# A change to a kernel

A Trainium2 kernel in Tile for eight cores. Each change is traced through the code before it is run; then its result is given, and at the end why.

## The inputs

From the reference program:

~~~python
D_MODEL = 1024
BATCH = 1
SEQ = 512
DEPTH = 2
GRID_W = 64
CTX_LEN = 256
HEAD_DIM = 64
MIX_HALF = D_MODEL // 2
N_MOD = 9
D_FF = ((8 * D_MODEL // 3 + 127) // 128) * 128
EPS = 1e-6
ROPE_THETA = 10000.0
NEG = -1e30
N_EVEN = (DEPTH + 1) // 2
N_ODD = DEPTH // 2
A_HEADS = MIX_HALF // HEAD_DIM
A_KV_HEADS = A_HEADS // 4
WINDOW = 128
A_BLOCK = 128
A_W = A_HEADS * HEAD_DIM
A_KV = A_KV_HEADS * HEAD_DIM
B_GROUPS = MIX_HALF // HEAD_DIM
B_CHUNK = 128
B_W = B_GROUPS * HEAD_DIM
EVEN_SPLIT = [A_W, A_W + A_KV, A_W + 2 * A_KV, A_W + 2 * A_KV + B_W]
EVEN_IN = A_W + 2 * A_KV + 2 * B_W
EVEN_MIX = A_W + B_W
POOL_WINDOWS = (2, 4, 8, 16)
C_GROUPS = len(POOL_WINDOWS)
C_W = MIX_HALF
C_GROUP_W = C_W // C_GROUPS
D_HEADS = MIX_HALF // HEAD_DIM
D_W = D_HEADS * HEAD_DIM
NA_ROWS = 8
NA_COLS = 16
ODD_SPLIT = [C_W, C_W + D_W, C_W + 2 * D_W]
ODD_IN = C_W + 3 * D_W
ODD_MIX = C_W + D_W
kernel_name = 'hybrid_dit_prefix_trunk'
_drawn_inputs = setup_float32
def setup_float32(seed: int = 0) -> dict:
    key = jax.random.key(0)
    ks = jax.random.split(key, 24)
    f32 = jnp.float32
    def nrm(k, shape, sd):
        return jax.random.normal(k, shape, f32) * sd
    d = D_MODEL
    return {
        'x': nrm(ks[0], (BATCH, SEQ, d), 1.0),
        'c': nrm(ks[1], (BATCH, d), 1.0),
        'ctx': nrm(ks[2], (BATCH, CTX_LEN, d), 1.0),
        'c_ctx': nrm(ks[3], (d,), 1.0),
        'ada_w': nrm(ks[4], (DEPTH, d, N_MOD * d), 0.5 * d ** -0.5),
        'ada_b': nrm(ks[5], (DEPTH, N_MOD * d), 0.02),
        'norm_g': 1.0 + nrm(ks[6], (DEPTH, 3, d), 0.05),
        'ffn_w_gu': nrm(ks[7], (DEPTH, 2, d, 2 * D_FF), d ** -0.5),
        'ffn_w_down': nrm(ks[8], (DEPTH, 2, D_FF, d), D_FF ** -0.5),
        'ev_w_in': nrm(ks[9], (N_EVEN, d, EVEN_IN), d ** -0.5),
        'ev_w_out': nrm(ks[10], (N_EVEN, EVEN_MIX, d), EVEN_MIX ** -0.5),
        'a_q_gain': 1.0 + nrm(ks[11], (N_EVEN, HEAD_DIM), 0.05),
        'a_k_gain': 1.0 + nrm(ks[12], (N_EVEN, HEAD_DIM), 0.05),
        'a_sink': nrm(ks[13], (N_EVEN, A_HEADS), 0.5),
        'b_v_gain': 1.0 + nrm(ks[14], (N_EVEN, B_W), 0.05),
        'b_ws': nrm(ks[15], (N_EVEN, B_GROUPS, B_CHUNK, B_CHUNK), B_CHUNK ** -0.5),
        'b_bias': 1.0 + nrm(ks[16], (N_EVEN, B_GROUPS, B_CHUNK), 0.1),
        'od_w_in': nrm(ks[17], (N_ODD, d, ODD_IN), d ** -0.5),
        'od_w_out': nrm(ks[18], (N_ODD, ODD_MIX, d), ODD_MIX ** -0.5),
        'c_w_pool': nrm(ks[19], (N_ODD, C_GROUPS, C_GROUP_W, C_GROUP_W), C_GROUP_W ** -0.5),
        'c_scale': 1.0 + nrm(ks[20], (N_ODD, C_W), 0.1),
        'd_q_gain': 1.0 + nrm(ks[21], (N_ODD, HEAD_DIM), 0.05),
        'd_k_gain': 1.0 + nrm(ks[22], (N_ODD, HEAD_DIM), 0.05),
        'd_rpb': nrm(ks[23], (N_ODD, D_HEADS, 2 * NA_ROWS - 1, 2 * NA_COLS - 1), 0.5),
    }
def setup_float32(seed=0):
    import zlib
    import numpy as np
    out = dict(_drawn_inputs(seed))
    spreads = {}
    factors = {'ctx': 3.138,
     'a_q_gain': 8.0,
     'a_k_gain': 8.0,
     'a_sink': 8.0,
     'b_v_gain': 8.0,
     'b_bias': 3.708,
     'c_scale': 3.056,
     'd_q_gain': 8.0,
     'd_k_gain': 8.0,
     'd_rpb': 8.0}
    for name, (base, spread) in spreads.items():
        noise = np.random.default_rng([zlib.crc32(name.encode()), seed]).standard_normal(out[name].shape)
        drawn = base * np.exp(spread * noise) if base else spread * noise
        out[name] = jnp.asarray(drawn.astype(out[name].dtype))
    for name, factor in factors.items():
        out[name] = (out[name] * factor).astype(out[name].dtype)
    return out
def setup_inputs():
    return {k: jnp.asarray(v).astype(jnp.bfloat16) for k, v in setup_float32(0).items()}
~~~

## The kernel

This version passes the check below. Parts that the changes do not touch are left out, as marked.

~~~python
import numpy as np
import ml_dtypes
from concourse import mybir
import concourse.bass as bass
from concourse.masks import make_identity
BF = mybir.dt.bfloat16
F32 = mybir.dt.float32
I32 = mybir.dt.int32
AF = mybir.ActivationFunctionType
OP = mybir.AluOpType
AX = mybir.AxisListType
ALL = ("core_a", "core_b", "hbm")
GROUPS = [list(range(8))]
EPS = 1e-6
GELU_C = 0.7978845608028654
def input_shard_spec():
    return {
        "ffn_w_down": (None, None, ALL, None),
        "b_v_gain": (None, ALL),
        "b_ws": (None, ALL, None, None),
        "b_bias": (None, ALL, None),
        "a_sink": (None, ALL),
        "c_w_pool": (None, ("core_a", "core_b"), "hbm", None),
        "c_scale": (None, ("core_a", "core_b")),
        "d_rpb": (None, ALL, None, None),
    }
def _rope_tables():
    t = np.arange(512)
    m = 16
    inv = 1.0 / (10000.0 ** (np.arange(m, dtype=np.float32) / m))
    ar = (t // 64).astype(np.float32)[:, None] * inv[None]
    ac = (t % 64).astype(np.float32)[:, None] * inv[None]
    cosv = np.concatenate([np.cos(ar), np.cos(ar), np.cos(ac), np.cos(ac)], 1)
    sinv = np.concatenate([-np.sin(ar), np.sin(ar), -np.sin(ac), np.sin(ac)], 1)
    both = np.stack([cosv, sinv], 1).reshape(4, 128, 2, 64).transpose(1, 2, 0, 3)
    return np.ascontiguousarray(both).astype(np.float32)
def _window_masks():
    i = np.arange(128)[:, None]
    j = np.arange(128)[None, :]
    prev = np.where(j >= i, 0.0, -1e30)
    nxt = np.where(j <= i, 0.0, -1e30)
    return np.stack([prev, nxt], 1).astype(ml_dtypes.bfloat16)
def _col_mask():
    c = np.arange(64)
    qs = np.clip(c - 8, 0, 48)
    kc = np.arange(64)[None, :]
    ok = (kc >= qs[:, None]) & (kc < qs[:, None] + 16)
    m = np.where(ok, 0.0, -1e30).astype(np.float32)
    return np.concatenate([m, m], 0).astype(ml_dtypes.bfloat16)
def _pool_mats():
    t = np.arange(512)
    out = np.zeros((4, 512, 512), np.float32)
    for g, w in enumerate((2, 4, 8, 16)):
        lo = np.clip(t - w // 2, 0, 512)
        hi = np.clip(t + w - w // 2, 0, 512)
        for q in range(512):
            out[g, lo[q]:hi[q], q] = 1.0 / (hi[q] - lo[q])
            out[g, q, q] -= 1.0
    out = out.reshape(4, 4, 128, 512).transpose(0, 2, 1, 3)
    return np.ascontiguousarray(out).astype(ml_dtypes.bfloat16)
LN2 = float(np.log(2.0))
C_, P_, Q_ = (0, 0, 32), (1, 32, 32), (2, 64, 32)
FFN_AT = ("start", "g0", "g1", "g2", "part", "d3", "d7")
class K:
    def __init__(self, tc, ins, outs):
        self.tc, self.nc, self.ins, self.out = tc, tc.nc, ins, outs[0]
    def run(self):
        tc = self.tc
        with (
            tc.sbuf_pool(name="cst", bufs=1) as self.cst,
            tc.sbuf_pool(name="wts", bufs=1) as self.wts,
            tc.sbuf_pool(name="wk", bufs=2) as self.wk,
            tc.sbuf_pool(name="xc", bufs=1) as self.xc,
            tc.psum_pool(name="psA", bufs=4) as self.psA,
            tc.psum_pool(name="psB", bufs=2) as self.psB,
            tc.manual_schedule(),
        ):
            self.body()
    def ps(self):
        return self.psA.tile([128, 512], F32, name="ps", tag="ps")
    def warm(self, t, n):
        for _ in range(n):
            self.nc.tensor.matmul(t[:, 0:512], self.ident[:], self.ident[:].unsqueeze(1).to_broadcast([128, 4, 128]),
                                  start=True, stop=True, skip_group_check=True)
        return t
    def big(self):
        return self.psB.tile([128, 1024], F32, name="big", tag="big")
    def load(self, out, in_):
        return self.nc.sync.dma_start(out=out, in_=in_)
    def dep(self, a, b):
        self.tc.add_manual_dep(a.ins, b.ins.name,
                               mybir.DependencyInfo(mybir.DependencyClass.Sync, mybir.DependencyReason.DATA), reason="pace")
    def wload(self, out, in_):
        d = self.nc.sync.dma_start(out=out, in_=in_)
        if len(self.wq) >= self.pace:
            self.dep(d, self.wq[-self.pace])
        self.wq.append(d)
        return d
    def rsqrt(self, v, n, tag):
        nc, wk = self.nc, self.wk
        V = nc.vector
        new = lambda s: wk.tile([128, n], F32, name="rq", tag=tag + s)
        y, t, u, w, o = [new(c) for c in "ytuwo"]
        nc.scalar.activation(y[:], v.bitcast(I32), AF.Exp, scale=-0.5 * LN2 / 2 ** 23, bias=self.seedb[:])
        V.scalar_tensor_tensor(t[:], y[:], 1 / 0.375 ** 2, y[:], OP.mult, OP.mult)
        V.tensor_tensor(u[:], t[:], v, OP.mult)
        V.scalar_tensor_tensor(w[:], u[:], -10.0 / 3, u[:], OP.add, OP.mult)
        V.scalar_tensor_tensor(o[:], w[:], 5.0, y[:], OP.add, OP.mult)
        return o
    def rsqrt_few(self, src, n, tag, scale, eps=EPS):
        v = self.wk.tile([128, n], F32, name="rv", tag=tag + "v")
        self.nc.gpsimd.tensor_scalar(v[:], src, scale, eps, OP.mult, OP.add)
        o = self.wk.tile([128, n], F32, name="ro", tag=tag + "o")
        self.nc.gpsimd.tensor_tensor(o[:], v[:], self.mhalf[:, 0:n], OP.pow)
        return o
    def setup(self):
        nc, cst, ins = self.nc, self.cst, self.ins
        cc = cst.tile([16, 128], BF, name="cc")
        nc.scalar.preload_act_table(AF.Exp)
        self.load(cc[0:8], ins["c"][0].rearrange("(k p) -> k p", p=128))
        self.load(cc[8:16], ins["c_ctx"][:].rearrange("(k p) -> k p", p=128))
        self.pid = pid = nc.sync.partition_id()
        apid = nc.scalar.partition_id()
        self.hin = hin = cst.tile([96, 1024], BF, name="hin")
        nc.scalar.dma_start(out=hin[0:32], in_=ins["ctx"][0].rearrange("(b q i) f -> q b i f", b=2, q=8)[bass.ds(apid, 1)].rearrange("o b i f -> (o b) i f"))
        nc.scalar.dma_start(out=hin[32:96], in_=ins["x"][0].rearrange("(b q i) f -> q b i f", b=4, q=8)[bass.ds(apid, 1)].rearrange("o b i f -> (o b) i f"))
        self.load_ada(0, [0])
        self.gin = gin = cst.tile([48, 128], BF, name="gin")
        nc.scalar.dma_start(out=gin[:], in_=ins["norm_g"].rearrange("l j (k p) -> (l j k) p", p=128))
        self.ident = cst.tile([128, 128], BF, name="ident")
        make_identity(nc, self.ident[:])
        self.seedb = cst.tile([128, 1], F32, name="seedb")
        nc.vector.memset(self.seedb[:], float(0.5 * LN2 * (127 - 0.043) + np.log(0.375)))
        self.ones_n = cst.tile([128, 128], BF, name="ones_n")
        nc.vector.memset(self.ones_n[:], 1.0 / 1024)
        self.one2 = cst.tile([1, 2], BF, name="one2")
        nc.vector.memset(self.one2[:], 1.0)
        self.mhalf = cst.tile([128, 4], F32, name="mhalf")
        nc.vector.memset(self.mhalf[:], -0.5)
        self.one1 = cst.tile([1, 128], BF, name="one1")
        nc.vector.memset(self.one1[:], 1.0)
        self.epsr = cst.tile([1, 2, 96], BF, name="epsr")
        hi = float(np.float32(EPS).astype(ml_dtypes.bfloat16))
        for i, e in enumerate((hi, EPS - hi)):
            nc.vector.memset(self.epsr[:, i], e)
        self.flip = cst.tile([128, 128], BF, name="flip")
        nc.gpsimd.memset(self.flip[:], 0.0)
        nc.gpsimd.affine_select(out=self.flip[:], in_=self.flip[:], compare_op=OP.not_equal, fill=1.0, base=-127,
                                pattern=[[1, 128]], channel_multiplier=1)
        th = cst.tile([16, 128], F32, name="th")
        nc.scalar.activation(th[:], cc[:], AF.Tanh, scale=0.5)
        nc.vector.tensor_scalar(th[:], th[:], 0.5, 0.5, OP.mult, OP.add)
        s2 = cst.tile([16, 128], BF, name="s2")
        nc.vector.tensor_tensor(s2[:], th[:], cc[:], OP.mult)
        pb = self.ps()[:].bitcast(BF)
        nc.tensor.transpose(pb[:, 0:16], s2[:], self.ident[0:16, 0:16])
        self.sc = cst.tile([128, 16], BF, name="sc")
        nc.vector.tensor_copy(self.sc[:], pb[:, 0:16])
    def setup_h(self):
        nc, cst = self.nc, self.cst
        self.h = cst.tile([128, 8, 96], F32, name="h")
        self.sq0 = self.wk.tile([128, 8, 96], BF, name="sq0", tag="sq0", bufs=1)
# ... lines 163 to 172 left out
        self.gT = cst.tile([128, 48], F32, name="gT")
        nc.vector.tensor_copy(self.gT[:], pb[:, 0:48])
    def load_ada(self, l, gs):
        ins = self.ins
        for g in gs:
            w = 256 if g < 4 else 128
            t = self.wk.tile([128, 8, 256], BF, name="awt", tag="awt", bufs=5)
            c0 = 2048 * g
            for k in (0, 4):
                self.wload(t[:, k:k + 4, 0:w], ins["ada_w"][l].rearrange("(k p) f -> p k f", p=128)[:, k:k + 4, bass.ds(self.pid * w + c0, w)])
            b = self.wk.tile([1, 256], BF, name="abt", tag="abt", bufs=5)
            self.load(b[:, 0:w], ins["ada_b"][l:l + 1, bass.ds(self.pid * w + c0, w)])
            self.awt[l, g] = t
            self.ab[l, g] = b
    def mods(self, l, gs, nm):
        for _ in self.mods_in(l, gs, nm):
            pass
        self.mods_send(nm)
    def mods_in(self, l, gs, nm):
        nc = self.nc
        n = sum(4 if g < 4 else 2 for g in gs)
        mine = self.cst.tile([128, n], F32, name="mm" + nm)
# ... lines 195 to 211 left out
    def mods_send(self, nm):
        l, gs, offs, mine = self.mod_src[nm]
        n = sum(4 if g < 4 else 2 for g in gs)
        every = self.cst.tile([128, 8, n], F32, name="me" + nm)
        with self.tc.collective(replica_groups=GROUPS, shared_outs=[every[:]], sems=1, stream="M") as cc:
            i = cc.remote_dma_broadcast_einops(every[:], mine[:], remote_sem=cc.sems[0], repeat="R p f -> S p R f")
            cc.wait_inc(cc.sems[0], i, acquire=[every[:]])
        self.mod_src[nm] = (l, gs, offs, every)
    def mods_use(self, nm):
        nc = self.nc
        l, gs, offs, every = self.mod_src[nm]
        for g in gs:
            for v in ([2 * g, 2 * g + 1] if g < 4 else [8]):
                mv = self.cst.tile([128, 8, 2], F32, name="mv%s_%d" % (nm, v))
                if g < 4:
                    src = every[:, 4 * (v % 2):4 * (v % 2) + 4, offs[g]:offs[g] + 4].rearrange("p r (a s) -> p r a s", s=2)
                    dst = mv[:].rearrange("p (r a) s -> p r a s", a=2)
                else:
                    src, dst = every[:, :, offs[g]:offs[g] + 2], mv[:]
                j = v % 3
                sub = v // 3
                if j == 1:
                    gs_ = self.gT[:, (l * 3 + sub) * 8:(l * 3 + sub) * 8 + 8]
                    if g < 4:
                        gs_ = gs_.rearrange("p (r a) -> p r a", a=2).unsqueeze(3).to_broadcast([128, 4, 2, 2])
                    else:
                        gs_ = gs_.unsqueeze(2).to_broadcast([128, 8, 2])
                    nc.vector.scalar_tensor_tensor(dst, src, 1.0, gs_, OP.add, OP.mult)
                elif j == 2 and sub != 1:
                    nc.vector.tensor_scalar(dst, src, 0.25, None, OP.mult)
                else:
                    nc.vector.tensor_copy(dst, src)
                self.E[l, v] = mv
    def mv(self, l, v, mb):
        s = 1 if mb[0] == 0 else 0
        return self.E[l, v][:, :, s:s + 1]
    def block(self, ags=(), a2as=(), more=()):
        outs = []
        self.sem = {}
        for sub, mb in ags:
            m, c0, n = mb
            shape = [128, 8, 8, n] if sub != 1 else [128, n // 16, 8, 128]
            za = self.za[m] = self.xc.tile(shape, BF, name="za", tag="za%d" % m)
            self.sem["g", m] = len(outs)
            outs.append(za[:])
        for mb in a2as:
            m, c0, n = mb
            for hh in range(2):
                got = self.got[m, hh] = self.xc.tile([128, 8, 4, n], BF, name="got", tag="got%d_%d" % (m, hh))
                self.send[m, hh] = self.xc.tile([128, 8, 4, n], BF, name="send", tag="send%d_%d" % (m, hh))
                self.sem["a", m, hh] = len(outs)
                outs.append(got[:])
        for key, t in more:
            self.sem[key] = len(outs)
            outs.append(t)
        return self.tc.collective(replica_groups=GROUPS, shared_outs=outs, sems=len(outs), stream="S")
# ... lines 268 to 280 left out
    def a2a_send(self, cc, mb, hh):
        m, c0, n = mb
        got, send = self.got[m, hh], self.send[m, hh]
        sem = cc.sems[self.sem["a", m, hh]]
        i = cc.remote_dma_broadcast_einops(got[:].rearrange("p r k t -> p r (k t)"), send[:].rearrange("p r k t -> p r (k t)"),
                                           remote_sem=sem, rearrange="R p S f -> S p R f")
        cc.wait_inc(sem, i, acquire=[got[:]])
    def n_sq(self, mb, hh):
        m, c0, n = mb
        if hh == 0:
            self.sq[m] = self.wk.tile([128, 8, 32], BF, name="sq", tag="sq", bufs=3)
        k = slice(4 * hh, 4 * hh + 4)
        self.nc.scalar.activation(self.sq[m][:, k, :], self.h[:, k, c0:c0 + n], AF.Square)
    def n_ha(self, l, sub, mb):
        m, c0, n = mb
        ha = self.ha[m] = self.wk.tile([128, 8, 32], F32, name="ha", tag="ha", bufs=3)
        self.nc.gpsimd.tensor_tensor(ha[:], self.h[:, :, c0:c0 + n], self.mv(l, 3 * sub + 1, mb).to_broadcast([128, 8, n]), OP.mult)
    def eps_in(self, p, n):
        for i in range(2):
            self.nc.tensor.matmul(p[:, 0:n], self.one1[:], self.epsr[:, i, 0:n], start=(i == 0), stop=False)
    def n_ss(self, mb, big=False, hot=0):
        nc = self.nc
        m, c0, n = mb
        p = self.warm(self.big() if big else self.ps(), hot)
        self.eps_in(p, n)
        for k in range(8):
            nc.tensor.matmul(p[:, 0:n], self.ones_n[:], self.sq[m][:, k, :], start=False, stop=(k == 7))
        self.ssp[m] = p
    def n_rs(self, mb):
        m, c0, n = mb
        self.rs[m] = self.rsqrt(self.ssp[m][:, 0:n], 32, "n")
    def n_z(self, l, sub, mb):
# ... lines 313 to 316 left out
        if sub != 1:
            z = self.wk.tile([128, 8, n], BF, name="z", tag="z%d" % m, bufs=1)
            nc.vector.tensor_tensor(z[:], ha[:], self.mv(l, 3 * sub, mb).to_broadcast([128, 8, n]), OP.add)
        else:
            z = self.wk.tile([128, n // 16, 8, 16], BF, name="z", tag="z%d" % m, bufs=1)
# ... lines 322 to 324 left out
    def tree(self, mb, hh):
        nc, wk = self.nc, self.wk
        m, c0, n = mb
        w = 4 * n
        g = self.got[m, hh][:].rearrange("p r k t -> p r (k t)")
        a = wk.tile([128, 4, w], BF, name="ra", tag="ra")
        nc.vector.tensor_tensor(a[:], g[:, 0:4], g[:, 4:8], OP.add)
        b = wk.tile([128, 2, w], BF, name="rb", tag="rb")
        nc.vector.tensor_tensor(b[:], a[:, 0:2], a[:, 2:4], OP.add)
        c = wk.tile([128, 4, n], F32, name="rc", tag="rc")
        nc.vector.tensor_tensor(c[:].rearrange("p k t -> p (k t)"), b[:, 0], b[:, 1], OP.add)
        return c
    def reduce(self, mb, hh):
        m, c0, n = mb
        c = self.tree(mb, hh)
        hs = self.h[:, 4 * hh:4 * hh + 4, c0:c0 + n]
        self.nc.vector.tensor_tensor(hs, hs, c[:], OP.add)
    def R_pe(self, mb, norm=True, hs=(0, 1)):
        m, c0, n = mb
        for hh in hs:
            g = self.got[m, hh]
            p = self.ps()
            for r in range(8):
                self.nc.tensor.matmul(p[:, 0:4 * n], self.ident[:], g[:, r].rearrange("p k t -> p (k t)"), start=(r == 0), stop=(r == 7))
            hs_ = self.h[:, 4 * hh:4 * hh + 4, c0:c0 + n]
            self.nc.vector.tensor_tensor(hs_, hs_, p[:, 0:4 * n].rearrange("p (k t) -> p k t", t=n), OP.add)
            if norm:
                self.n_sq(mb, hh)
    def R(self, mb, norm=True, hs=(0, 1)):
        for hh in hs:
            self.reduce(mb, hh)
            if norm:
                self.n_sq(mb, hh)
    def N(self, l, sub, mb):
        self.n_ha(l, sub, mb)
        self.n_ss(mb)
        self.N2(l, sub, mb)
    def N2(self, l, sub, mb):
        self.n_rs(mb)
        self.n_z(l, sub, mb)
        self.ag_send(self.cc, sub, mb)
    def load_gu(self, l, f):
        i = 2 * l + f
        wg = self.wts.tile([128, 8, 704], BF, name="wg%d" % i, tag="wg", bufs=3)
        src = self.ins["ffn_w_gu"][l, f].rearrange("(k p) f -> p k f", p=128)
        for k in (0, 4):
            for u in range(2):
                self.wload(wg[:, k:k + 4, 352 * u:352 * u + 352], src[:, k:k + 4, bass.ds(self.pid * 352 + 2816 * u, 352)])
        self.Wg[l, f] = wg
    def load_down(self, l, f, after=None):
        i = 2 * l + f
        wd = self.wts.tile([128, 3, 1024], BF, name="wd%d" % i, tag="wd", bufs=3)
        d = self.ins["ffn_w_down"][l, f]
        w = self.wload(wd[:, 0, :], d[0:128])
        if after is not None:
            self.dep(w, after)
        self.wload(wd[:, 1, :], d[128:256])
        self.wload(wd[0:96, 2, :], d[256:352])
        self.Wd[l, f] = wd
# ... lines 384 to 396 left out
    def ffn(self, l, f, mb, hooks=None, ags=(), late=False, inside=False, hot=0):
        nc, wk = self.nc, self.wk
        m, c0, n = mb
        T = 8 * n
        hooks = hooks or {}
        assert all(k in FFN_AT for k in hooks)
        def at(pt):
            for fn in hooks.get(pt, ()):
                fn()
        zall = self.za[m]
        wg = self.Wg[l, f]
        act = [wk.tile([128, 256], BF, name="act", tag="act%d" % i) for i in range(3)]
        def up():
            at("start")
            for mt in range(3):
# ... lines 412 to 417 left out
                e = wk.tile([128, 256], F32, name="eg", tag="eg")
# ... lines 419 to 425 left out
            def part(d, mts):
                for mt in mts:
                    if mt == 0 and (d % 2 == 0 or d == 7):
                        pt = self.ps()
                        ps[d] = pt[:, 0:T]
                        if d < 6:
                            ps[d + 1] = pt[:, T:2 * T]
                    mm = 128 if mt < 2 else 96
                    nc.tensor.matmul(ps[d], wd[0:mm, mt, 128 * d:128 * d + 128], act[mt][0:mm],
                                     start=(mt == 0 and (d % 2 == 0 or d == 7)), stop=(mt == 2), skip_group_check=True)
# ... lines 436 to 457 left out
    def attn_S(self, b, keys, mask):
        nc, wk = self.nc, self.wk
# ... lines 460 to 481 left out
        w = o
        if self.sink is not None:
            nc.tensor.matmul(s[:, o:o + 1], self.one1[:], self.sink[:], start=True, stop=True, skip_group_check=True)
            w = o + 1
        nm = wk.tile([128, 1], F32, name="nmax", tag="nmax", bufs=4)
        nc.vector.tensor_reduce(nm[:], s[:, 0:w], AX.X, OP.max, negate=True)
        pr = wk.tile([128, 776], BF, name="prob", tag="prob", bufs=3)
        sm = wk.tile([128, 1], F32, name="psum", tag="psum", bufs=4)
        nc.scalar.activation(pr[:, 0:w], s[:, 0:w], AF.Exp, bias=nm[:], accum_out=sm[:])
        return pr, sm
    def attn_T(self, st, nk, hot=0):
        nc, wk = self.nc, self.wk
        pr, sm = st
        ptb = self.warm(self.ps(), hot)[:].bitcast(BF)
        for j in range(nk):
            nc.tensor.transpose(ptb[:, 128 * j:128 * j + 128], pr[:, 128 * j:128 * j + 128], self.ident[:])
        pT = wk.tile([128, 768], BF, name="probT", tag="probT", bufs=3)
        w = 128 * (nk // 2) if nk == 6 else 0
        if w:
            nc.vector.tensor_copy(pT[:, 0:w], ptb[:, 0:w])
        nc.scalar.copy(pT[:, w:128 * nk], ptb[:, w:128 * nk])
        rc = wk.tile([128, 1], F32, name="prec", tag="prec", bufs=4)
        nc.vector.reciprocal(rc[:], sm[:])
        return pT, rc
    def attn_V(self, st, keys, out):
        nc = self.nc
        pT, rc = st
        o = self.ps()
        for j, kb in enumerate(keys):
            nc.tensor.matmul(o[:, 0:64], pT[:, 128 * j:128 * j + 128], self.v[kb], start=(j == 0), stop=(j == len(keys) - 1))
        nc.vector.tensor_scalar(out, o[:, 0:64], rc[:], None, OP.mult)
    def attn(self, todo, hot=(0, 0)):
        n = len(todo)
        st, tt = {}, {}
        def S(i):
            st[i] = self.attn_S(*todo[i][:3])
        def T(i):
            tt[i] = self.attn_T(st[i], len(todo[i][1]), hot[min(i, 1)])
        def V(i):
            self.attn_V(tt[i], todo[i][1], todo[i][3])
        for i in range(n + 2):
            if i < n:
                S(i)
            if 0 <= i - 2 < n:
                V(i - 2)
            if 0 <= i - 1 < n:
                T(i - 1)
            yield
    def out_proj(self, l, mb, mixT, wo):
        nc = self.nc
        for d in range(8):
            p = self.ps()
            nc.tensor.matmul(p[:, 0:256], wo[:, 128 * d:128 * d + 128], mixT[:], start=True, stop=True)
            self.copy_out(l, 1, mb, d, p, d % 2)
            if d % 4 == 3:
                self.a2a_send(self.cc, mb, d // 4)
    def heads_T(self, mb, qr, need_q=True, hot=0):
        nc = self.nc
        m = mb[0]
        pb = self.warm(self.ps(), hot)[:].bitcast(BF)
        for a in ((1, 0) if need_q else (1,)):
            for j in range(2):
                o = 256 * a + 128 * j
                nc.tensor.transpose(pb[0:64, o:o + 128], qr[:, j, a], self.ident[:])
        k = self.kTm[m] = self.xc.tile([64, 256], BF, name="kT", tag="kT%d" % m)
        nc.scalar.copy(k[:], pb[0:64, 256:512])
        if need_q:
            q = self.xc.tile([64, 256], BF, name="qT", tag="qT%d" % m)
            nc.vector.tensor_copy(q[:], pb[0:64, 0:256])
        for j in range(2):
            self.kT[2 * m + j] = k[:, 128 * j:128 * j + 128]
            if need_q:
                self.qT[2 * m + j] = q[:, 128 * j:128 * j + 128]
    def load_even(self):
        nc, cst, ins, pid = self.nc, self.cst, self.ins, self.pid
        w = ins["ev_w_in"][0].rearrange("(k p) f -> p k f", p=128)
        self.wev = self.wts.tile([128, 8, 320], BF, name="wev", tag="wmix")
# ... lines 559 to 561 left out
        self.gb = cst.tile([128, 3, 64], BF, name="gb")
# ... lines 563 to 565 left out
        self.snk = cst.tile([1, 1], BF, name="snk")
        self.load(self.snk[:], ins["a_sink"][0:1])
        self.bia = cst.tile([128, 1], BF, name="bia")
        self.load(self.bia[:], ins["b_bias"][0].rearrange("o i -> i o"))
        self.wsn = cst.tile([128, 128], BF, name="wsn")
        self.load(self.wsn[:], ins["b_ws"][0, 0])
        self.wmask = cst.tile([128, 2, 128], BF, name="wmask")
        self.load(self.wmask[:], nc.inline_tensor(_window_masks(), name="wmask_c")[:])
        self.rope = cst.tile([128, 2, 4, 64], F32, name="rope")
        self.wload(self.rope[:], nc.inline_tensor(_rope_tables(), name="rope_c")[:])
        self.woe = self.wts.tile([128, 1024], BF, name="woe", tag="wo", bufs=2)
        self.wload(self.woe[0:64], ins["ev_w_out"][0, bass.ds(pid * 64, 64)])
        self.wload(self.woe[64:128], ins["ev_w_out"][0, bass.ds(pid * 64 + 512, 64)])
    def setup_even(self):
        nc, cst = self.nc, self.cst
        gb, rope = self.gb, self.rope
        V = nc.vector
        self.gq = cst.tile([128, 2, 64], F32, name="gq")
        V.tensor_scalar(self.gq[:, 0], gb[:, 0], 0.125, None, OP.mult)
        V.tensor_copy(self.gq[:, 1], gb[:, 1])
        self.gv = cst.tile([128, 64], F32, name="gv")
        V.tensor_copy(self.gv[:], gb[:, 2])
        self.gbias = cst.tile([128, 1], F32, name="gbias")
        V.tensor_scalar(self.gbias[:], self.bia[:], 0.5, None, OP.mult)
        pb = self.ps()[:].bitcast(BF)
        nc.tensor.transpose(pb[:, 0:128], self.wsn[:], self.ident[:])
        self.wsT = cst.tile([128, 128], BF, name="wsT")
        nc.scalar.mul(self.wsT[:], pb[:, 0:128], 0.5)
    def setup_rope(self):
        nc, cst, rope = self.nc, self.cst, self.rope
        V = nc.vector
        self.ropeC = cst.tile([128, 4, 2, 64], F32, name="ropeC")
        self.ropeS = cst.tile([128, 4, 2, 64], F32, name="ropeS")
        gsw = cst.tile([128, 2, 64], F32, name="gsw")
        g4 = self.gq[:].rearrange("p q (a b i) -> p (q a) b i", a=2, b=2)
        s4 = gsw[:].rearrange("p q (a b i) -> p (q a) b i", a=2, b=2)
        for b in range(2):
            V.tensor_copy(s4[:, :, b], g4[:, :, 1 - b])
        for out, i, g in ((self.ropeC, 0, self.gq), (self.ropeS, 1, gsw)):
            V.tensor_tensor(out[:], rope[:, i].unsqueeze(2).to_broadcast([128, 4, 2, 64]),
                            g[:].unsqueeze(1).to_broadcast([128, 4, 2, 64]), OP.mult)
    def even_part(self, mb, hot=0):
        nc, xc, wk = self.nc, self.xc, self.wk
        V = nc.vector
        m = mb[0]
        z = self.za[m]
        pt = self.big()
        p = pt[:].rearrange("p (j f) -> p j f", j=2)
        for j in range(2):
            for k in range(8):
                nc.tensor.matmul(p[:, j, 0:320], z[:, j, k], self.wev[:, k, :], start=(k == 0), stop=(k == 7))
            yield
        qk4 = p[:, :, 0:128].rearrange("p j (a d) -> p j a d", a=2)
        sq = wk.tile([128, 2, 2, 64], F32, name="sq2", tag="qsq")
        nc.scalar.activation(sq[:], qk4, AF.Square)
        uv = wk.tile([128, 2, 2, 64], F32, name="uv", tag="uv", bufs=3)
        nc.scalar.copy(uv[:].rearrange("p j a d -> p j (a d)"), p[:, :, 192:320])
        v = xc.tile([128, 2, 64], BF, name="v", tag="v%d" % m)
        nc.scalar.copy(v[:], p[:, :, 128:192])
        self.v[2 * m], self.v[2 * m + 1] = v[:, 0], v[:, 1]
        rp = wk.tile([128, 2, 128], F32, name="rp", tag="rp")
        ss = wk.tile([128, 4], F32, name="ss2", tag="qss")
        sums = lambda: V.tensor_reduce(ss[:], sq[:].rearrange("p j a d -> p (j a) d"), AX.X, OP.add)
        if m:
            x0 = 2 * m - 2
            fl = lambda t: t[:, x0:x0 + 2].rearrange("p t a d -> p t (a d)")
            sums()
            V.tensor_tensor(rp[:], p[:, :, 0:128], fl(self.ropeC), OP.mult)
            t2 = wk.tile([128, 2, 128], F32, name="rt2", tag="rt2")
            g = lambda t: t.rearrange("p j (g b i) -> p j g b i", b=2, i=16)
            for b in range(2):
                V.tensor_tensor(g(t2[:])[:, :, :, b], g(p[:, :, 0:128])[:, :, :, 1 - b], g(fl(self.ropeS))[:, :, :, b], OP.mult)
        else:
            V.tensor_tensor(rp[:], p[:, :, 0:128], self.gq[:].rearrange("p a d -> p (a d)").unsqueeze(1).to_broadcast([128, 2, 128]), OP.mult)
            sums()
        rs = self.rsqrt_few(ss[:], 4, "q", 1.0 / 64)
        if m:
            V.tensor_tensor(rp[:], rp[:], t2[:], OP.add)
        yield
        qr = wk.tile([128, 2, 2, 64], BF, name="qr", tag="qr")
        V.tensor_tensor(qr[:].rearrange("p j a d -> p (j a) d"), rp[:].rearrange("p j (a d) -> p (j a) d", a=2),
                        rs[:].unsqueeze(2).to_broadcast([128, 4, 64]), OP.mult)
        yield
        self.heads_T(mb, qr, True, hot)
        self.uv[m] = uv
        yield
    def gmlp(self, mb):
        nc, wk = self.nc, self.wk
        V = nc.vector
        m = mb[0]
        uv = self.uv[m]
        x2 = wk.tile([128, 2, 2, 64], F32, name="x2", tag="x2")
        fl = lambda t: t[:].rearrange("p j a d -> p (j a d)")
        nc.scalar.activation(x2[:], uv[:], AF.Square)
        V.scalar_tensor_tensor(fl(x2), fl(x2), 1.0 / 0.044715, fl(uv), OP.add, OP.mult)
        nc.scalar.activation(x2[:], x2[:], AF.Tanh, scale=GELU_C * 0.044715)
        yield
        gl = wk.tile([128, 2, 2, 64], F32, name="gl", tag="gl")
        V.scalar_tensor_tensor(fl(gl), fl(x2), 1.0, fl(uv), OP.add, OP.mult)
        vv = wk.tile([128, 2, 64], F32, name="vv", tag="vv")
        sq = wk.tile([128, 2, 64], F32, name="sq2", tag="gsq")
        nc.scalar.activation(sq[:], gl[:, :, 1], AF.Square)
        nc.gpsimd.tensor_tensor(vv[:], gl[:, :, 1], self.gv[:].unsqueeze(1).to_broadcast([128, 2, 64]), OP.mult)
        yield
        ss = wk.tile([128, 2], F32, name="ss2", tag="gss")
        V.tensor_reduce(ss[:], sq[:], AX.X, OP.add)
        rv = self.rsqrt_few(ss[:], 2, "g", 1.0 / 64, 4 * EPS)
        yield
        vb = wk.tile([128, 2, 64], BF, name="vb", tag="vb")
        V.tensor_tensor(vb[:], vv[:], rv[:].unsqueeze(2).to_broadcast([128, 2, 64]), OP.mult)
        pm = self.warm(self.ps(), 2 if m else 0)
        nc.tensor.matmul(pm[:, 0:128], self.wsT[:], vb[:].rearrange("p t d -> p (t d)"), start=True, stop=True)
        yield
        V.scalar_tensor_tensor(self.cat[m][:, :, 1], pm[:, 0:128].rearrange("p (t d) -> p t d", t=2), self.gbias[:], gl[:, :, 0], OP.add, OP.mult)
        yield
    def even_out(self, l, mb, hot=0):
        nc = self.nc
        m = mb[0]
        pb = self.warm(self.ps(), hot)[:].bitcast(BF)
        for j in range(2):
            nc.tensor.transpose(pb[:, 128 * j:128 * j + 128], self.cat[m][:, j].rearrange("p a d -> p (a d)"), self.ident[:])
        mixT = self.wk.tile([128, 256], BF, name="mixT", tag="mixT")
        nc.vector.tensor_copy(mixT[:], pb[:, 0:256])
        self.out_proj(l, mb, mixT, self.woe)
    def even_item(self, b):
        mask = lambda b, kb: None if b < 2 or kb < 2 or kb == b else self.wmask[:, 0 if kb < b else 1]
        keys = [0, 1] if b < 2 else [0, 1] + list(range(max(2, b - 1), min(5, b + 1) + 1))
        return b, keys, mask, self.cat[b // 2][:, b % 2, 0]
    def load_odd(self):
        nc, cst, ins, pid = self.nc, self.cst, self.ins, self.pid
        self.woo = self.wts.tile([128, 1024], BF, name="woo", tag="wo", bufs=2)
        self.wload(self.woo[0:64], ins["od_w_out"][0, bass.ds(pid * 64 + 512, 64)])
        self.wog = self.wts.tile([128, 1024], BF, name="wog")
        self.wload(self.wog[:], ins["od_w_out"][0, bass.ds((pid // 2) * 128, 128)])
        self.wp = cst.tile([64, 128], BF, name="wp")
        self.load(self.wp[:], ins["c_w_pool"][0, 0])
        self.csc = cst.tile([128, 1], BF, name="csc")
        self.load(self.csc[:], ins["c_scale"][:].rearrange("o i -> i o"))
        self.gb2 = cst.tile([128, 2, 64], BF, name="gb2")
        self.load(self.gb2[:, 0], ins["d_q_gain"][0:1].to_broadcast([128, 64]))
        self.load(self.gb2[:, 1], ins["d_k_gain"][0:1].to_broadcast([128, 64]))
        rp = nc.dram_tensor("rpb_pad", [576], BF)
        rb = cst.tile([1, 576], BF, name="rb")
# ... lines 709 to 711 left out
        self.rrun = cst.tile([128, 468], BF, name="rrun")
        self.load(self.rrun[:], bass.AP(rp[:].tensor, 0, [[31, 2], [1, 64], [1, 468]]))
        self.cm = cst.tile([128, 64], BF, name="cm")
        self.load(self.cm[:], nc.inline_tensor(_col_mask(), name="cmask_c")[:])
    def load_od_in(self):
        ins, pid = self.ins, self.pid
        w = ins["od_w_in"][0].rearrange("(k p) f -> p k f", p=128)
        self.wod = self.wts.tile([128, 8, 256], BF, name="wod", tag="wmix")
        for i, c0 in enumerate((512, 0, 1024, 1536)):
            self.wload(self.wod[:, :, 64 * i:64 * i + 64], w[:, :, bass.ds(pid * 64 + c0, 64)])
        self.pm = self.cst.tile([128, 4, 512], BF, name="pm")
        src = self.nc.inline_tensor(_pool_mats(), name="pool_c")[bass.ds(pid // 2, 1)].rearrange("o p t f -> (o p) t f")
        for t in (0, 2):
            self.wload(self.pm[:, t:t + 2], src[:, t:t + 2])
    def setup_gd(self):
        cst, V = self.cst, self.nc.vector
        self.gd = cst.tile([128, 2, 64], F32, name="gd")
        V.tensor_scalar(self.gd[:, 0], self.gb2[:, 0], 0.125, None, OP.mult)
        V.tensor_copy(self.gd[:, 1], self.gb2[:, 1])
        self.c32 = cst.tile([128, 1], F32, name="c32")
        V.tensor_copy(self.c32[:], self.csc[:])
    def setup_odd(self, part):
        nc, cst = self.nc, self.cst
        V = nc.vector
        c32 = self.c32
        if part == 1:
            pb = self.ps()[:].bitcast(BF)
            nc.tensor.transpose(pb[:, 0:64], self.wp[:], self.ident[0:64, 0:64])
            self.wpT = cst.tile([128, 64], BF, name="wpT")
            nc.scalar.activation(self.wpT[:], pb[:, 0:64], AF.Copy, scale=c32[:])
            return
        if part == 2:
            for hh in range(2):
                p = self.ps()
                nc.tensor.matmul(p[64:128, :], self.wpT[:], self.wog[:, 512 * hh:512 * hh + 512], start=True, stop=True)
                nc.scalar.copy(self.woo[64:128, 512 * hh:512 * hh + 512], p[64:128, :])
            return
        self.tab = cst.tile([128, 14, 64], BF, name="tab")
        r = self.rrun[:]
        for hh in range(2):
            p = self.ps()
            src = bass.AP(r.tensor, r.offset + 217 * hh, [list(r.ap[0]), [31, 7], [1, 64]])
            nc.tensor.matmul(p[:, 0:448], self.flip[:], src, start=True, stop=False)
            nc.tensor.matmul(p[:, 0:448], self.ident[:], self.cm[:].unsqueeze(1).to_broadcast([128, 7, 64]), start=False, stop=True)
            nc.scalar.copy(self.tab[:, 7 * hh:7 * hh + 7], p[:, 0:448].rearrange("p (r c) -> p r c", c=64))
    def odd_part(self, mb, hot=(0, 0)):
        nc, xc, wk = self.nc, self.xc, self.wk
        V = nc.vector
# ... lines 760 to 763 left out
        c0 = 0 if m else 128
        self.warm(pt, hot[0])
        for j in range(2):
            for k in range(8):
                nc.tensor.matmul(p[:, j, c0:256], z[:, j, k], self.wod[:, k, c0:], start=(k == 0), stop=(k == 7))
            yield
        a0 = 0 if m else 1
        na = 2 - a0
        src = p[:, :, 0:256].rearrange("p j (a x d) -> p j a x d", a=2, x=2)[:, :, a0:, 0]
        sq = wk.tile([128, 2, 2, 64], F32, name="sq2", tag="qsq")
        nc.scalar.activation(sq[:, :, 0:na], src, AF.Square)
        v = xc.tile([128, 2, 64], BF, name="v", tag="v%d" % m)
        nc.scalar.copy(v[:], p[:, :, 192:256])
        self.v[2 * m], self.v[2 * m + 1] = v[:, 0], v[:, 1]
        if m:
            xp = xc.tile([128, 2, 64], BF, name="xp", tag="xp%d" % m)
            nc.scalar.copy(xp[:], p[:, :, 64:128])
            self.xp[2 * m], self.xp[2 * m + 1] = xp[:, 0], xp[:, 1]
        rp = wk.tile([128, 2, 2, 64], F32, name="rp", tag="rp")
        ss = wk.tile([128, 2, 2], F32, name="ss2", tag="qss")
        V.tensor_reduce(ss[:, :, a0:], sq[:, :, 0:na], AX.X, OP.add)
        V.tensor_tensor(rp[:, :, a0:], src, self.gd[:, a0:].unsqueeze(1).to_broadcast([128, 2, na, 64]), OP.mult)
        if m == 0:
            V.memset(ss[:, :, 0:1], 64.0)
        rs = self.rsqrt_few(ss[:].rearrange("p j a -> p (j a)"), 4, "q", 1.0 / 64)
        yield
        qr = wk.tile([128, 2, 2, 64], BF, name="qr", tag="qr")
        V.tensor_tensor(qr[:, :, a0:], rp[:, :, a0:],
                        rs[:].rearrange("p (j a) -> p j a", a=2)[:, :, a0:].unsqueeze(3).to_broadcast([128, 2, na, 64]), OP.mult)
        yield
        self.heads_T(mb, qr, m != 0, hot[1])
        yield
    def pool(self):
        nc = self.nc
        p = self.warm(self.ps(), 5)
        for b in range(2, 6):
            nc.tensor.matmul(p[64:128, :], self.xp[b], self.pm[:, b - 2], start=(b == 2), stop=(b == 5))
        for i in range(2):
            self.mixT[i] = self.xc.tile([128, 256], BF, name="mixo", tag="mixo%d" % i)
            nc.scalar.copy(self.mixT[i][64:128, :], p[64:128, 256 * i:256 * i + 256])
    def odd_out(self, l, mb, mid=None):
        nc = self.nc
        i = mb[0] - 1
        pb = self.ps()[:].bitcast(BF)
        for j in range(2):
            nc.tensor.transpose(pb[0:64, 128 * j:128 * j + 128], self.at[i][:, j], self.ident[:])
        nc.vector.tensor_copy(self.mixT[i][0:64, :], pb[0:64, 0:256])
        if mid:
            mid()
        self.out_proj(l, mb, self.mixT[i], self.woo)
    def final(self, mb, hh, pe):
        nc, wk = self.nc, self.wk
        m, c0, n = mb
        g = self.got[m, hh]
        hb = wk.tile([128, 4, 32], BF, name="hb", tag="hb")
# ... lines 819 to 831 left out
        om = wk.tile([rows, w], BF, name="om", tag="om%d" % rows, bufs=1)
# ... lines 833 to 839 left out
    def store(self, mb, hh, engs):
        m = mb[0]
        o = self.out[0].rearrange("(b r i) f -> b i r f", b=4, r=8)
        oe = self.oe[m, hh]
        w = oe.shape[2]
        for q in range(512 // w):
            for j in range(2):
                p0, f0 = 32 * q + 16 * j, 512 * hh + w * q
                engs[(q + j) % len(engs)].dma_start(out=o[2 * m - 2 + j, :, :, f0:f0 + w], in_=oe[p0:p0 + 16])
    def body(self):
# ... lines 850 to 852 left out
        self.ssp, self.sq, self.rs, self.ha, self.z, self.za = {}, {}, {}, {}, {}, {}
        self.got, self.send, self.qT, self.kT, self.kTm, self.v, self.xp, self.cat, self.mixT, self.uv = {}, {}, {}, {}, {}, {}, {}, {}, {}, {}
        C, P, Q = C_, P_, Q_
# ... lines 856 to 859 left out
        sq = self.sq0
# ... lines 861 to 864 left out
        rs = self.rsqrt(p[:, 0:96], 96, "i")
        def ha_of(mb):
            m, c0, n = mb
            ha = self.ha[m] = self.wk.tile([128, 8, 32], F32, name="ha", tag="ha", bufs=3)
            nc.vector.tensor_tensor(ha[:], self.h[:, :, c0:c0 + n], rs[:, c0:c0 + n].unsqueeze(1).to_broadcast([128, 8, n]), OP.mult)
        ha_of(C)
        with self.block([(0, C), (0, P), (0, Q)]) as cc:
            self.mods_use("a")
            for mb in (C, P, Q):
# ... lines 874 to 878 left out
                z = self.z[m] = self.wk.tile([128, 8, n], BF, name="z", tag="z%d" % m, bufs=1)
# ... lines 880 to 899 left out
        def mods_b():
            self.mods(0, [1], "b")
            self.mods_use("b")
        def mods_d():
            self.mods(0, [2, 3, 4], "d")
        nx = lambda g, k=1: (lambda: [next(g, None) for _ in range(k)])
        R = lambda mb: (lambda: self.R(mb))
        N = lambda l, sub, mb: (lambda: self.N(l, sub, mb))
        def side(l, sub, mb, pe=False, end="d3"):
            r = self.R_pe if pe else self.R
            return {"g0": [] if pe else [lambda: r(mb, False, (0,))],
                    "g1": [lambda: r(mb, False, (0, 1) if pe else (1,))],
                    "g2": [lambda: self.n_sq(mb, 0), lambda: self.n_sq(mb, 1), lambda: self.n_ha(l, sub, mb)],
                    "part": [lambda: self.n_ss(mb, True)], end: [lambda: self.N2(l, sub, mb)]}
        def fast(l, sub, mb):
            return {"g0": [lambda: self.R_pe(mb), lambda: self.n_ha(l, sub, mb)],
                    "g1": [lambda: self.n_ss(mb), lambda: self.N2(l, sub, mb)]}
        def both(a, *more):
            out = {k: list(v) for k, v in a.items()}
            for o in more:
                for k, v in o.items():
                    out.setdefault(k, []).extend(v)
            return out
        for m in range(3):
            self.cat[m] = self.xc.tile([128, 2, 2, 64], BF, name="cat", tag="cat%d" % m)
        self.ffn(0, 0, C, {"g2": [mods_b]}, late=True, hot=12)
        mods_d()
        self.ffn(0, 0, P, both({"g0": [lambda: self.mods_use("d")]}, side(0, 1, C), {"d7": [self.setup_even, self.setup_rope]}), [(1, C)])
        ec, ep, eq = self.even_part(C, 3), self.even_part(P), self.even_part(Q)
        gc, gp, gq = self.gmlp(C), self.gmlp(P), self.gmlp(Q)
        self.ffn(0, 0, Q, both({"g1": [nx(ec, 2)], "d7": [nx(ec)]}, side(0, 1, P, end="d7"), {"g2": [nx(ec)], "d3": [nx(ec)]}), [(1, P)])
        self.sink = self.snk
        with self.block([(1, Q)], [C]) as self.cc:
            atc = self.attn([self.even_item(0), self.even_item(1)], (3, 0))
            mc = self.mods_in(1, [0, 1, 2, 3, 4], "c")
            next(mc)
            next(atc)
            self.R_pe(Q, True, (0,))
            self.R_pe(Q, True, (1,))
            next(atc)
            self.n_ha(0, 1, Q)
            self.n_ss(Q)
            nx(gc)()
            self.N2(0, 1, Q)
            next(atc)
            next(mc)
            next(atc)
            nx(ep, 2)()
            nx(gc)()
            nx(gc)()
            nx(ep)()
            nx(eq, 2)()
            next(mc)
            nx(ep)()
            nx(gc)()
            nx(eq)()
            nx(ep)()
            nx(gc)()
            nx(eq)()
            next(mc)
            self.even_out(0, C, 7)
        nx(eq)()
        at = self.attn([self.even_item(b) for b in (2, 3, 4, 5)], (2, 2))
        nx(gp)()
        next(at)
        nx(gp)()
        nx(gq)()
        next(mc)
        self.mods_send("c")
        next(at)
        nx(gp)()
        nx(gq)()
        with self.block([(2, C)]) as self.cc:
            self.R_pe(C)
            self.n_ha(0, 2, C)
            next(at)
            self.n_ss(C)
            nx(gp)()
            nx(gq)()
            self.N2(0, 2, C)
            next(at)
            nx(gp)()
        with self.block([(2, P)], [P, Q, C]) as self.cc:
            self.even_out(0, P, 2)
            nx(gq, 2)()
            self.ffn(0, 1, C, {"g0": [nx(at)],
                               "g1": [nx(at)],
                               "g2": [lambda: self.R_pe(P), lambda: self.n_ha(0, 2, P), lambda: self.even_out(0, Q)],
                               "part": [lambda: self.n_ss(P, True), lambda: self.N2(0, 2, P)],
                               "d7": [lambda: self.R_pe(Q), lambda: self.n_ha(0, 2, Q), lambda: self.mods_use("c")]}, inside=True)
        self.ffn(0, 1, P, both({"start": [lambda: self.n_ss(Q, False, 4)], "g0": [lambda: self.N2(0, 2, Q)]}, side(1, 0, C, True)), [(2, Q), (0, C)])
        self.ffn(0, 1, Q, both(side(1, 0, P), {"d7": [self.setup_gd]}), [(0, P)])
        self.ffn(1, 0, C, side(1, 0, Q), [(0, Q)])
        self.ffn(1, 0, P, side(1, 1, C), [(1, C)])
        oc, op, oq = self.odd_part(C), self.odd_part(P, (1, 0)), self.odd_part(Q, (4, 0))
        self.ffn(1, 0, Q, both({"g1": [nx(oc, 2)], "d7": [nx(oc)]}, side(1, 1, P, end="d7"), {"g2": [nx(oc)], "d3": [nx(oc)]}), [(1, P)])
        self.sink = None
        self.at = [self.xc.tile([128, 2, 64], BF, name="at", tag="at%d" % i) for i in range(2)]
        at = self.attn([(b, [2, 3, 4, 5, 0, 1], "bias", self.at[b // 2 - 1][:, b % 2]) for b in range(2, 6)], (4, 0))
        with self.block([(1, Q)], [P]) as self.cc:
            self.setup_odd(0)
# ... lines 1001 to 1014 left out
            for _ in range(4):
                next(at)
            self.odd_out(1, P)
            next(at)
# ... lines 1019 to 1022 left out
            def norm_p():
                self.n_ss(P)
                self.N2(1, 2, P)
# ... lines 1026 to 1028 left out
        oe = self.wts.tile([64, 2, 8, 256], BF, name="oe", tag="wg", bufs=3)
        self.oe[1, 0], self.oe[1, 1] = oe[:, 0], oe[:, 1]
        self.oe[2, 0] = self.wts.tile([64, 8, 256], BF, name="oeq0", tag="wd", bufs=3)[:]
        self.oe[2, 1] = self.wts.tile([32, 8, 512], BF, name="oeq1", tag="wg", bufs=3)[:]
# ... lines 1033 to 1042 left out
def kernel(tc, ins, outs):
    K(tc, ins, outs).run()
~~~

## The check

Each version is built for the chip and then run in the instruction-level simulator with its race detector on. The run must end, and the outputs must be finite and agree with the reference within bounds. A version can fail by a data race, a semaphore race, a deadlock, NaN or inf, wrong values, a read of memory that it has not written, or a refusal by the build. The simulator fills memory that was never written with NaN and refuses most reads of bytes that still belong to an earlier tile. Tile gives a tile its slot at its first write; tiles of one tag take their slots in the order in which the code first writes them, while other ready work may be reordered; a deadlock over slots is found when the kernel is built.

## Change 1, to the kernel above

~~~diff
--- before.py
+++ after.py
@@ -107,11 +107,9 @@
         V.scalar_tensor_tensor(w[:], u[:], -10.0 / 3, u[:], OP.add, OP.mult)
         V.scalar_tensor_tensor(o[:], w[:], 5.0, y[:], OP.add, OP.mult)
         return o
-    def rsqrt_few(self, src, n, tag, scale, eps=EPS):
-        v = self.wk.tile([128, n], F32, name="rv", tag=tag + "v")
-        self.nc.gpsimd.tensor_scalar(v[:], src, scale, eps, OP.mult, OP.add)
+    def rsqrt_few(self, v, n, tag, eps=EPS):
         o = self.wk.tile([128, n], F32, name="ro", tag=tag + "o")
-        self.nc.gpsimd.tensor_tensor(o[:], v[:], self.mhalf[:, 0:n], OP.pow)
+        self.nc.gpsimd.scalar_tensor_tensor(o[:], v, eps, self.mhalf[:, 0:n], OP.add, OP.pow)
         return o
     def setup(self):
         nc, cst, ins = self.nc, self.cst, self.ins
@@ -617,7 +615,7 @@
             yield
         qk4 = p[:, :, 0:128].rearrange("p j (a d) -> p j a d", a=2)
         sq = wk.tile([128, 2, 2, 64], F32, name="sq2", tag="qsq")
-        nc.scalar.activation(sq[:], qk4, AF.Square)
+        nc.scalar.activation(sq[:], qk4, AF.Square, scale=0.125)
         uv = wk.tile([128, 2, 2, 64], F32, name="uv", tag="uv", bufs=3)
         nc.scalar.copy(uv[:].rearrange("p j a d -> p j (a d)"), p[:, :, 192:320])
         v = xc.tile([128, 2, 64], BF, name="v", tag="v%d" % m)
@@ -638,7 +636,7 @@
         else:
             V.tensor_tensor(rp[:], p[:, :, 0:128], self.gq[:].rearrange("p a d -> p (a d)").unsqueeze(1).to_broadcast([128, 2, 128]), OP.mult)
             sums()
-        rs = self.rsqrt_few(ss[:], 4, "q", 1.0 / 64)
+        rs = self.rsqrt_few(ss[:], 4, "q")
         if m:
             V.tensor_tensor(rp[:], rp[:], t2[:], OP.add)
         yield
@@ -664,12 +662,12 @@
         V.scalar_tensor_tensor(fl(gl), fl(x2), 1.0, fl(uv), OP.add, OP.mult)
         vv = wk.tile([128, 2, 64], F32, name="vv", tag="vv")
         sq = wk.tile([128, 2, 64], F32, name="sq2", tag="gsq")
-        nc.scalar.activation(sq[:], gl[:, :, 1], AF.Square)
+        nc.scalar.activation(sq[:], gl[:, :, 1], AF.Square, scale=0.125)
         nc.gpsimd.tensor_tensor(vv[:], gl[:, :, 1], self.gv[:].unsqueeze(1).to_broadcast([128, 2, 64]), OP.mult)
         yield
         ss = wk.tile([128, 2], F32, name="ss2", tag="gss")
         V.tensor_reduce(ss[:], sq[:], AX.X, OP.add)
-        rv = self.rsqrt_few(ss[:], 2, "g", 1.0 / 64, 4 * EPS)
+        rv = self.rsqrt_few(ss[:], 2, "g", 4 * EPS)
         yield
         vb = wk.tile([128, 2, 64], BF, name="vb", tag="vb")
         V.tensor_tensor(vb[:], vv[:], rv[:].unsqueeze(2).to_broadcast([128, 2, 64]), OP.mult)
@@ -771,7 +769,7 @@
         na = 2 - a0
         src = p[:, :, 0:256].rearrange("p j (a x d) -> p j a x d", a=2, x=2)[:, :, a0:, 0]
         sq = wk.tile([128, 2, 2, 64], F32, name="sq2", tag="qsq")
-        nc.scalar.activation(sq[:, :, 0:na], src, AF.Square)
+        nc.scalar.activation(sq[:, :, 0:na], src, AF.Square, scale=0.125)
         v = xc.tile([128, 2, 64], BF, name="v", tag="v%d" % m)
         nc.scalar.copy(v[:], p[:, :, 192:256])
         self.v[2 * m], self.v[2 * m + 1] = v[:, 0], v[:, 1]
@@ -784,8 +782,8 @@
         V.tensor_reduce(ss[:, :, a0:], sq[:, :, 0:na], AX.X, OP.add)
         V.tensor_tensor(rp[:, :, a0:], src, self.gd[:, a0:].unsqueeze(1).to_broadcast([128, 2, na, 64]), OP.mult)
         if m == 0:
-            V.memset(ss[:, :, 0:1], 64.0)
-        rs = self.rsqrt_few(ss[:].rearrange("p j a -> p (j a)"), 4, "q", 1.0 / 64)
+            V.memset(ss[:, :, 0:1], 1.0)
+        rs = self.rsqrt_few(ss[:].rearrange("p j a -> p (j a)"), 4, "q")
         yield
         qr = wk.tile([128, 2, 2, 64], BF, name="qr", tag="qr")
         V.tensor_tensor(qr[:, :, a0:], rp[:, :, a0:],
~~~

### Trace

1. Hunks in order.
 - `rsqrt_few`: the signature loses `src` and `scale`; the tile `rv` (tags `qv`, `gv`) goes; the two Pool instructions become one `gpsimd.scalar_tensor_tensor(o[:], v, eps, self.mhalf[:, 0:n], OP.add, OP.pow)`.
 - `even_part`: `Square` of `qk4` gets `scale=0.125`; the call loses `1.0 / 64`.
 - `gmlp`: `Square` of `gl[:, :, 1]` gets `scale=0.125`; the call passes `4 * EPS` as the fourth argument.
 - `odd_part`: `Square` of `src` gets `scale=0.125`; the memset of `ss[:, :, 0:1]` goes from 64.0 to 1.0; the call loses `1.0 / 64`.
 No PSUM bank, semaphore, collective or DMA is touched.

2. Argument order. The new signature is `(self, v, n, tag, eps=EPS)`. The calls are `(ss[:], 4, "q")`, `(ss[:], 2, "g", 4 * EPS)` and `(ss[:].rearrange("p j a -> p (j a)"), 4, "q")`. In each, v, n, tag and eps land in their own positions. The printed callers are three and all three are changed. A caller in an omitted line would pass `scale` in the place of `eps`; the omitted parts of `odd_part` stand before the warm-up, and the norm calls use `rsqrt`, so nothing printed points at a fourth caller.

3. Arithmetic of the scale. ACTIVATE computes func(scale * in + bias), as the Trainium skill's ScalarE page gives it, so the square is (0.125 x)² = x²/64. The factor 1/64 is a power of two, so the rounded square is the old one shifted by six exponents. The sum over 64 elements then equals the old sum divided by 64, up to nothing but underflow. Before, v = ss · (1/64) + eps; now v = ss' + eps with ss' = ss/64. For `gmlp`, eps is 4·EPS in both. Values agree to fp32 rounding.

4. Question: does the memset row in `odd_part` agree? For m == 0, `a0` is 1, `na` is 1, `V.tensor_reduce(ss[:, :, 1:], sq[:, :, 0:1], ...)` writes columns j·2+1, and `V.memset(ss[:, :, 0:1], 1.0)` fills columns 0 and 2. Before, 64/64 + eps gave about 1; now 1 + eps gives about 1. `rs` is read only at `[:, :, a0:]`, so columns 0 and 2 are not used anyway. All four columns are written before the Pool read: closed by the memset.

5. Operand semantics. `scalar_tensor_tensor(out, in0, scalar, in1, op0, op1)` is used in the code as (in0 op0 scalar) op1 in1: `V.scalar_tensor_tensor(w[:], u[:], -10.0 / 3, u[:], OP.add, OP.mult)` means (u − 10/3)·u. The new one is (v + eps) pow mhalf, which is (v + eps)^−0.5, the base first and the exponent second, as in the old `tensor_tensor(o, v, mhalf, OP.pow)`. The operand order closes it for value.

6. Legality on the engine. GpSimd cannot touch PSUM. `v` is `ss`, a `wk` tile in SBUF; `mhalf` is `cst` in SBUF; `o` is `wk` in SBUF. All are F32, `[128, n]` with n 4 or 2, and `mhalf` is `[128, 4]`, sliced `0:n`. `ss` in `even_part` is `[128, 4]`, in `gmlp` `[128, 2]`; the rearranged one is `[128, 4]`. Shapes match.
 Question: may Pool run `scalar_tensor_tensor` at all? The passing printed code issues `tensor_scalar`, `tensor_tensor`, `memset` and `affine_select` on `nc.gpsimd`, and `scalar_tensor_tensor` only on VectorE. The Trainium skill does not say that GpSimd lacks this op: its list of GPSIMD operations is partial, and its Pool page describes a two-input body with two read FIFOs, which this instruction fits, with an immediate between. `pow` already runs on Pool as a tensor-tensor ALU op, and `add` as a scalar op. The question stays open for the build; no printed line and no page settles it. It is the main residual risk.

7. The ACTIVATE with scale on PSUM input. `qk4` and `src` are views of a PSUM `big` tile; the output `sq` is F32 SBUF. A float scale with `Square` differs from the old instruction only by an immediate. `nc.scalar.activation(th[:], cc[:], AF.Tanh, scale=0.5)` shows the form. The table need is unchanged, being the same function.

8. Data order around the shorter Pool chain. In `even_part` with m = 1: ScalarE writes `sq`; VectorE `sums()` reads `sq` and writes `ss`; Pool reads `ss` and writes `o`; VectorE reads `rs[:]` in the `qr` product. Before, the intermediate `rv` was written and read by Pool alone. Now the release of `ss` hangs on the one new Pool instruction instead of the old `tensor_scalar`. Tile tracks each of these accesses and puts in the waits, so the removed write-read pair on Pool takes its own dependency with it and leaves no dangling wait.

9. Slots. Tag `qss` has two bufs: the C, P, Q calls of `even_part` write ss slots 0, 1, 0; the third write waits for the Pool read of the first, whose inputs (`ss`, `mhalf`) come from earlier steps. Tag `qo` likewise: the third `o` waits for the `qr` product of C. In the even sequence, `nx(ec)` is exhausted up to its `qr` step in the ffn of Q before `nx(ep, 2)` and `nx(eq, 2)`; eq's first `rs` comes at its third `next`, after `nx(ep)` has passed the third one and C's `qr` is long traced. No cycle arises, since the new instruction sits where the old pair sat. For `gss`/`go`: gc's `rv` is read at its `vb` step, gp uses the other slot and gq then takes gc's again; the third (gq) comes after gc's `vb`. Closed by the same trace order as before with one access fewer.

10. Space. Tags `qv` and `gv` of `rv` disappear, at two bufs each; nothing grows.
 Question: does tag `gv` collide with another name? `self.gv` is in `cst` under its own tag, not in `wk`; and `rv` in `gmlp` now names the returned `o`. No reader of the old tile remains.

11. NaN. `pow` with −0.5 of v + eps: v is a sum of squares, so at least 0, and eps is 1e-6 or 4e-6; the base is positive. Eps added as an immediate in fp32 keeps the old size. Closed by `self.mhalf` being memset to −0.5 in `setup`.

12. Weighing. Values, shapes, slots and order all hold. The riskiest new access is the Pool `scalar_tensor_tensor` with `OP.pow`, reading `ss` and `mhalf`: both are SBUF fp32, written by `V.tensor_reduce`/`V.memset` and by `setup`, and the operand order matches the printed use on VectorE. What remains is a possible build refusal of that op on that engine, which nothing printed shows. The forecast is that the version passes.

Verdict before the run: it passes the check (chance of passing: 77 in 100).

### Result

The version was refused by the build.

~~~text
ValueError: I-917: Engine Pool is invalid for TensorScalarPtr instruction. Must be DVE. A scalar_tensor_tensor runs only on the Vector engine (DVE), and the compiler refuses the program. Use nc.vector.scalar_tensor_tensor
~~~

## Trying a fix

The message says that a `scalar_tensor_tensor`, named there TensorScalarPtr, runs only on the Vector engine, and that engine Pool is invalid for it. Change 1 brings it about with one line of `rsqrt_few`: `self.nc.gpsimd.scalar_tensor_tensor(o[:], v, eps, self.mhalf[:, 0:n], OP.add, OP.pow)`. Step 6 left this question open. All three callers reach that line; every other printed `scalar_tensor_tensor` is on VectorE. A repair has to add `eps` and raise to -0.5 without that form on Pool, keeping `scale=0.125` and the removal of `rv`. The add can go in place on `v` with a VectorE `tensor_scalar`, and Pool can keep the passing kernel's `tensor_tensor` with `OP.pow`. Moving the whole line to VectorE would rest on `OP.pow` there, which no printed line uses.

~~~diff
--- before.py
+++ after.py
@@ -110,5 +110,6 @@
     def rsqrt_few(self, v, n, tag, eps=EPS):
         o = self.wk.tile([128, n], F32, name="ro", tag=tag + "o")
-        self.nc.gpsimd.scalar_tensor_tensor(o[:], v, eps, self.mhalf[:, 0:n], OP.add, OP.pow)
+        self.nc.vector.tensor_scalar(v, v, eps, None, OP.add)
+        self.nc.gpsimd.tensor_tensor(o[:], v, self.mhalf[:, 0:n], OP.pow)
         return o
     def setup(self):
~~~

Both instructions have forms that the passing kernel already issues on their engines, so the refusal goes. The add follows the reduce, and in `odd_part` the memset, that fill `ss`; nothing else reads `ss`, so the in-place write changes no other value, and Tile orders Pool's read after it. Pool still runs one instruction and no tile is added. The small remaining risk is a numerical or ordering fault that the build refusal hid. Chance of passing: 93 in 100.

The patched version passed the check.

The run confirms that the build accepts the patched helper and that the check passes; the patched version was not run on a chip. The patch cures the fault and keeps `scale=0.125` and the removal of `rv`. It gives up the fusion: the helper issues two instructions again, with the add now on VectorE. The forecast's "forms that the passing kernel already issues" is too strong: the printed `tensor_scalar` calls with `None` use `OP.mult`.

## Why change 1 failed

The rule that decides the case is the builder's, stated by its message: the kind of instruction that `scalar_tensor_tensor` becomes is tied to one engine, whatever its operands hold. Before the change `rsqrt_few` used `tensor_scalar` and `tensor_tensor`, and Pool accepts both. The build refuses this version, so no program exists and nothing reaches a chip.

The trace in hindsight. Step 6 reached the right line and asked the right question, "may Pool run `scalar_tensor_tensor` at all?", then leaned on absence, with two read FIFOs as support. FIFOs that could feed two inputs say nothing about whether the builder accepts the instruction on Pool. Step 12 then ranked the refusal as mere residue, as "nothing printed shows" it. The printed code does hint at it: every other `scalar_tensor_tensor` goes through `V` or `nc.vector`. That is a hint, not proof; the message is the first to state the rule.

Steps 3 and 4 hold: the patched version passes with the 1/64 folded into `Square` and with the memset of 1.0. Step 9's order holds: `eq`'s `rs` is made at its third `next`, after `ep` has passed its third and its fourth.

To carry over. When a change fuses two Pool instructions into a `scalar_tensor_tensor`, check that Pool takes that instruction kind: the builder allows it on the Vector engine only, although Pool accepts `tensor_scalar` and `tensor_tensor` separately.
